# A change to a kernel

A Trainium2 kernel in raw Bass. Each change is traced through the code before it is run; then its result is given, and at the end why.

## The inputs

From the reference program:

~~~python
D_MODEL = 1024
BATCH = 1
SEQ = 512
DEPTH = 1
HEAD_DIM = 128
N_HEADS = D_MODEL // HEAD_DIM
GDN_HEADS = N_HEADS // 2
NSA_HEADS = N_HEADS - GDN_HEADS
GDN_WIDTH = GDN_HEADS * HEAD_DIM
NSA_WIDTH = NSA_HEADS * HEAD_DIM
GDN_CONV = 4
GDN_CHUNK = 64
CMP_BLOCK = 32
CMP_STRIDE = 16
SEL_BLOCK = 64
N_SELECT = 16
WINDOW = 512
Q_BLOCK = 128
D_FF = 2816
FFN_CONV = 3
N_GATES = 3
IN_SPLITS = (GDN_WIDTH, GDN_WIDTH, GDN_WIDTH, GDN_WIDTH, GDN_HEADS, GDN_HEADS,
             NSA_WIDTH, HEAD_DIM, HEAD_DIM, HEAD_DIM, HEAD_DIM, HEAD_DIM, HEAD_DIM,
             N_GATES * NSA_HEADS)
N_IN = 4 * GDN_WIDTH + 2 * GDN_HEADS + NSA_WIDTH + 6 * HEAD_DIM + N_GATES * NSA_HEADS
EPS = 1e-6
NEG_INF = -1e30
FORCE_BONUS = 1e4
CHUNK = 64
N_META = 16
META_PAD = (CHUNK - N_META % CHUNK) % CHUNK
RMS_EPS = 1e-6
GLA_HEADS = 4
GLA_DK = D_MODEL // 8
GLA_DV = D_MODEL // 4
GLA_GATE_RANK = 16
GLA_GATE_NORM = 16.0
GLA_QK = GLA_HEADS * GLA_DK
GLA_VW = GLA_HEADS * GLA_DV
def setup_inputs(seed=0):
    out = dict(first_inputs(seed))
    for name, value in second_inputs(seed + 1).items():
        if name != "x":
            out[name + "_2"] = value
    return out
def setup_inputs(seed=0):
    import zlib
    import numpy as np
    out = dict(_drawn_inputs(seed))
    spreads = {}
    factors = {'norm1_w': 4.274,
     'gdn_out_norm_w': 5.154,
     'nsa_q_norm_w': 8.0,
     'nsa_k_norm_cmp': 29.367,
     'nsa_k_norm_slc': 8.0,
     'nsa_k_norm_win': 8.0,
     'cmp_k_pos': 8.0,
     'cmp_v_pos': 61.259,
     'norm2_w': 3.692,
     'ffn_conv_b': 3.82,
     'gla_b_gate_2': 2.83,
     'gla_norm_w_2': 98.561,
     'ssd_d_2': 200.0,
     'ssd_norm_w_2': 182.304,
     'ln_final_w_2': 22.825,
     'ln_mix_w_2': 3.583,
     'ssd_conv_b_2': 32.753,
     'ln_ffn_w_2': 64.0}
    for name, (base, spread) in spreads.items():
        noise = np.random.default_rng([zlib.crc32(name.encode()), seed]).standard_normal(out[name].shape)
        drawn = base * np.exp(spread * noise) if base else spread * noise
        out[name] = __import__('jax').numpy.asarray(drawn.astype(out[name].dtype))
    for name, factor in factors.items():
        out[name] = (out[name] * factor).astype(out[name].dtype)
    return out
~~~

## The kernel

This version passes the check below. Parts that the changes do not touch are left out, as marked.

~~~python
import concourse.bass as bass
from concourse import mybir
from contextlib import ExitStack
# ... lines 4 to 9 stand in the diff
M, A_, S_ = ALU.mult, ALU.add, ALU.subtract
NEG = -1e30
EPS = 1e-6
class Mark:
    def __init__(self, name, sem, base):
        self.name, self.sem, self.base = name, sem, base
class Line:
    def __init__(self, e):
        self.e, self.met, self.sent, self.end = e, {}, {}, None
    def wait_ge(self, mark, v):
        v += mark.base
        if v > self.met.get(mark.sem.name, 0):
            self.e.wait_ge(mark.sem, v)
            self.met[mark.sem.name] = v
    def then_inc(self, ins, mark):
        ins.then_inc(mark.sem, 1)
        self.sent[mark.name] = self.sent.get(mark.name, 0) + 1
        self.end = (mark, self.sent[mark.name])
    def settle(self):
        self.wait_ge(*self.end)
CHAINS = [
    [("ada_w", 2), ("w1", 24), ("at_s", 48), ("kV_mm", 3), ("ff", 68), ("qk_mm", 12), ("glo_mm", 2), ("vt_mm", 16),
     ("gk_t", 4), ("up_mm", 8), ("dt_mm", 1), ("x_mm", 48), ("gb_mm", 8), ("usk", 12), ("us", 8), ("w2", 8),
     ("wq_mm", 16), ("u_t", 128), ("v_mm", 63), ("vd", 8)],
    [("ada", 22), ("G_mm", 5), ("vm_mm", 4), ("gkd_mm", 4), ("t_mm", 16), ("ijw_mm", 3)],
    [("cmp_h", 4), ("tm_mm", 5), ("g0_mm", 26), ("co_mm", 4), ("gS0_mm", 4), ("dt_c", 2), ("dt_e", 1), ("z_mm", 32),
     ("ab_mm", 96)],
    [("u_mm", 15), ("at_t", 48), ("go_mm", 4), ("gat_mm", 4), ("tM_mm", 4)],
    [("u_all", 15), ("g1_mm", 26), ("wS_mm", 3), ("ga_mm", 16), ("tB_mm", 4)],
    [("me_mm", 1), ("cmp2", 2), ("dc_mm", 2), ("g2_mm", 26), ("go_all", 4), ("gS_mm", 16), ("tBm_mm", 4)],
    [("at_pv", 16), ("go_mm2", 8), ("ss_mm", 32)],
    [("g3_mm", 26), ("gsq_mm", 4), ("cb_mm", 4)],
    [("gall", 4), ("sg_mm", 16)],
    [("scv", 1), ("st_sq", 40)],
    [("hi", 32), ("sco", 16), ("ge_u", 128)],
    [("sc_end", 9), ("wex", 4), ("ph", 64)],
    [("cvs", 12), ("dc_a", 4), ("at_ex", 48), ("c_o", 4), ("fs", 22), ("qk_a", 4), ("vt", 16), ("ga", 16), ("pj_x",
     48), ("gbs", 8), ("mh", 8), ("stg", 96)],
    [("hid", 2), ("me_a", 2), ("g0_sc", 5), ("go_sq", 4), ("fhi", 22), ("gln", 2), ("ge", 8), ("oh", 8), ("dt_x",
     3), ("pj_z", 32)],
    [("me_sq", 1), ("u_sq", 15), ("at_pt", 48), ("go_rt", 4), ("ge_x", 4), ("cv2s", 24)],
    [("u_sr", 5), ("g1_sc", 5), ("go_hi", 4), ("gk_x", 4), ("pj_t", 16)],
    [("w1a", 10), ("g0_ex", 1), ("g2_sc", 5), ("go_c", 8), ("pj_tM", 4)],
    [("at_hi", 16), ("gsq", 8), ("pj_tB", 4)],
    [("g1_ex", 1), ("g3_sc", 5), ("grt", 4), ("pj_tBm", 4)],
    [("g2_ex", 1), ("g3_ex", 1), ("sga", 16)],
    [("ve", 1216), ("fin", 8)],
    [("ada_sum", 22), ("go_rc", 4), ("r1", 8), ("fc", 44), ("qk_v", 8), ("glo", 2), ("G", 5), ("vm", 4), ("om", 8), ("up", 8), ("raw0", 2), ("dt_v", 2), ("ctm", 8), ("gm", 8), ("r2", 8), ("pq", 16), ("seld", 8),
     ("gw", 64), ("fr", 8)],
    [("mods", 1), ("nq", 32), ("wdf", 4), ("pl", 64)],
    [("h", 32), ("wsel", 4)],
    [("ve_end", 9), ("ijw", 3)],
    [("w1v", 2), ("blk", 2), ("u_rc", 5), ("at_mx", 48), ("state", 3), ("go_lo", 4), ("fg", 22), ("gcum", 1),
     ("gkn", 4), ("ol", 8), ("cv2", 24), ("ml", 8), ("ab", 96)],
    [("cv", 12), ("tm", 5), ("at_p", 48), ("c_vn", 3), ("flo", 22), ("ge_d", 4), ("dt_av", 1), ("xe", 32)],
    [("u_fin", 15), ("at_lo", 16), ("go_m", 4), ("rd", 16), ("gk_d", 4), ("ss", 32)],
    [("me_v", 2), ("kc", 2), ("me_h", 1), ("g0_dv", 21), ("ge_n", 4), ("pj_cb", 4)],
    [("dc_v", 3), ("g1_dv", 21), ("gk_c", 4), ("xd", 32)],
    [("g2_dv", 21), ("gkd", 4), ("yi", 16)],
    [("g3_dv", 21), ("gS0", 4), ("yp", 16)],
    [("g2_rd", 1), ("g3_rd", 1), ("gat", 4), ("yv", 16)],
    [("gS", 28), ("mrc", 4)],
    [("grc", 4), ("dgd", 4)],
    [("grs", 4), ("yl", 16)],
]
class Sems:
    def __init__(self, nc, ctx):
        self.made = {}
        for row in CHAINS:
            sem, base = ctx.enter_context(nc.semaphore(row[0][0])), 0
            for name, n in row:
                self.made[name] = Mark(name, sem, base)
                base += n
        self.nc, self.ctx = nc, ctx
    def __call__(self, name):
        if name not in self.made:
            self.made[name] = Mark(name, self.ctx.enter_context(self.nc.semaphore(name)), 0)
        return self.made[name]
def weave(*gens):
    gens = [[g, n, 0.0] for g, n in gens]
    while gens:
        for x in list(gens):
# ... lines 92 to 108 left out
def ts(e, out, a, s1, op0, s2=None, op1=None):
    if op1 is None:
        return e.tensor_scalar(out, a, s1, None, op0)
    return e.tensor_scalar(out, a, s1, s2, op0, op1)
def stt(e, out, a, x, b, op0, op1):
    return e.scalar_tensor_tensor(out=out, in0=a, scalar=x, in1=b, op0=op0, op1=op1)
def bc(ap, n):
    a = ap.unsqueeze(2)
    return a.to_broadcast([a.shape[0], a.shape[1], n])
def rep(ap, n):
    a = ap.unsqueeze(1)
    return a.to_broadcast([a.shape[0], n, a.shape[2]])
def flat(ap):
    return ap.rearrange("p a b -> p (a b)")
def quad(ap):
    return ap.rearrange("p (a b) -> p a b", a=4)
CONST = {}
GT = 128
ND = 512 - GT
def const_array():
    import numpy as np
    CONST.clear()
# ... lines 131 to 148 left out
    parts.append(("iota", np.broadcast_to(i, (128, 128))))
    off = 0
    for name, a in parts:
        CONST[name] = (off, a.shape[1])
        off += a.shape[1]
# ... lines 154 to 212 left out
def _build(nc, D, ctx):
    s = Sems(nc, ctx)
    def sb(name, shape, dt=F32, c=ctx):
        return c.enter_context(nc.sbuf_tensor(name, shape, dt))
    cst = sb("cst", [128, D["consts"].shape[1]])
    C = {k: cst[:, o:o + n] for k, (o, n) in CONST.items()}
    cols = sb("cols", [128, D["cols"].shape[1]])
# ... lines 220 to 239 left out
    ident = C["ident"]
# ... lines 241 to 258 left out
    with ExitStack() as ar:
# ... lines 260 to 280 left out
        with ExitStack() as a2:
# ... lines 282 to 285 left out
            PC = sb("PC", [32, 128], F32, a2)
# ... lines 287 to 302 left out
    with ExitStack() as ar:
        oT = sb("oT", [128, 8, 512], F32, ar)
        qk = sb("qk", [128, 8, 512], F32, ar)
        with ExitStack() as am:
# ... lines 307 to 311 left out
            msk = sb("msk", [128, 1024], U32, am)
# ... lines 313 to 326 left out
    lt, ltm = flat(oT[:, 0:4, :]), oT[:, 4, 0:64]
    g2w = oT[0:16, 5, :]
    glo = flat(oT[:, 6:8, :])[0:16, 0:528]
# ... lines 330 to 359 left out
            CTg = sb("CTg", [128, 528], F32, a2)
        gsb = sb("gsb", [128, 8, 512], F32, ar)
        with ExitStack() as a2:
            y23 = [sb(f"y23_{j}", [128, 2, 512], R32, a2) for j in range(2)]
        x2 = sb("x2", [128, 8, 512], F32, ar)
        ysl = [sb(f"ysl{j}", [128, 2, 512], R32, ar) for j in range(3)]
        ya2 = sb("ya2", [128, 8, 512], F32, ar)
        mt = [sb(f"mt{j}", [128, 512], F32, ar) for j in range(3)]
        nb[3] = norm_bufs(3, ar)
        sb("up_to_raw", [128, 1532], F32, ar)
        ysl = [sb(f"ysl{j}", [128, 2, 512], R32, ar) for j in range(3, 6)] + ysl
    dtx, al2, xsm = xd[:, 0:160], flat(sg[:, :, :])[:, 0:256], flat(dg[:, :, :])[0:16, :]
    with ExitStack() as ar:
        sb("choice_lists", [128, 8192], F32, ar)
        pqT = sb("pqT", [128, 16, 512], F32, ar)
        sall = sb("sall", [128, 4, 16, 128], F32, ar)
    IN_SALL = {0: 0, 1: 1, 2: 3, 3: 2}
    gsel = sb("gsel", [128, 2, 128], U32)
    with ExitStack() as ar:
        s_ = sb("s_", [128, 16, 128], F32, ar)
        sr = sb("sr", [128, 256], F32, ar)
        top = sb("top", [128, 16, 16], F32, ar)
        tix = sb("tix", [128, 16, 16], U32, ar)
        sel = sb("sel", [128, 3, 128], F32, ar)
        red8 = sb("red8", [128, 2, 8], F32, ar)
        tops = [top, cols[:, 0:256].rearrange("p (n k) -> p n k", n=16), top, top]
        tixs = [tix, cst[:, 256:512].bitcast(U32).rearrange("p (n k) -> p n k", n=16), tix, tix]
        Ah = [sb(f"Ah{j}", [128, 4, 128], F32, ar) for j in range(2)]
        Bh = [sb(f"Bh{j}", [128, 4, 128], F32, ar) for j in range(2)]
        ub = [sb(f"ub{j}", [128, 1024], F32, ar) for j in range(2)]
        stage = [sb(f"stage{j}", [128, 128, 64], F32, ar) for j in range(2)]
        gst = [sb(f"gst{j}", [128, ND], F32, ar) for j in range(2)]
# ... lines 392 to 401 stand in the diff
        sb("past_choice", [128, 656], F32, ar)
        sb("ub_kept", [128, 2048], F32, ar)
        ph = [sb(f"ph{j}", [128, 2, ND], R32, ar) for j in range(2)]
        pl = [sb(f"pl{j}", [128, 2, ND], R32, ar) for j in range(2)]
        with ExitStack() as a2:
            ub += [sb(f"ub{j}", [128, 1024], F32, a2) for j in range(2, 6)]
        x3 = sb("x3", [128, 8, 512], F32, ar)
        acc = sb("acc", [128, 1024], F32, ar)
        gwt = sb("gwt", [128, 128], F32, ar)
        fin = sb("fin", [128, 8, 512], F32, ar)
        sb("past_rows", [128, 2048], F32, ar)
        nb[4] = norm_bufs(4, ar)
    plan = _plan()
    SLOT = {(n, i): k for k, (n, i, _, _) in enumerate(plan)}
    PART = {}
    for k, e in enumerate(plan):
        if e[3]:
            PART[k] = len(PART)
    WHOLE = {q: k for k, q in PART.items()}
    freed, used = {}, {}
    def load(y, k):
        name, i, n, parts = plan[k]
        if k >= 4:
            if k - 4 in PART:
                y.wait_ge(s("parts"), PART[k - 4] + 1)
            else:
                y.wait_ge(*freed[k - 4])
        y.e.dma_start(ring[k % 4][:, 0:n], D[name][i][:, 0:n]).then_inc(s(f"ring{k % 4}").sem, 16)
    def loads(y, name, lo, hi):
        for i in range(lo, hi):
            load(y, SLOT[name, i] + 4)
# ... lines 433 to 464 left out
    def end_sc(a):
        a.then_inc(a.e.activation(dots[:, 0:1], C["ones"][:, 0:1], ACT.Copy), s("sc_end"))
# ... lines 467 to 471 left out
    def mm(p, out, pairs, start=True, stop=True, check=True):
        for i, (l, r) in enumerate(pairs):
            ins = p.e.matmul(out, l, r, start=start and i == 0, stop=stop and i == len(pairs) - 1,
                             skip_group_check=not check)
        return ins
    def mm3(p, out, pairs, start=True, stop=True, check=True):
        each = []
        for (ah, al), (bh, bl) in pairs:
            each += [(ah, bh), (ah, bl), (al, bh)]
        return mm(p, out, each, start, stop, check)
    def tr(p, out, in_):
        k = in_.shape[0]
# ... lines 484 to 495 left out
    def dense(p, name, n0, n1, per, kt, rhs, ready, place, free, sem, v0, s0=0):
        for i in range(n0 // per, n1 // per):
            w = tiles(take(p, name, s0 + i), per, kt)
            if i == 0 and ready is not None:
# ... lines 500 to 502 left out
                for k in range(kt):
                    p.wait_ge(*ready(k))
                    for a in range(per):
                        ins = mm3(p, place(a), [(w(a, k), rhs(k))], k == 0, k == kt - 1)
# ... lines 507 to 509 left out
            else:
                for a in range(per):
# ... lines 512 to 514 left out
                    p.then_inc(mm3(p, place(n), [(w(a, k), rhs(k)) for k in range(kt)]), sem)
# ... lines 516 to 520 left out
    def column_sums(p, out, sq, start, stop=True):
        for j in range(4):
            ins = p.e.matmul(out[:, j:j + 1], sq[:, 128 * j:128 * j + 128], C["ones"][:, 0:1], start=start and j == 0,
                             stop=stop, skip_group_check=True)
        return ins
    def on_all_rows(p, out, r):
        for j in range(4):
            ins = p.e.matmul(out[:, 128 * j:128 * j + 128], r[:, j:j + 1].to_broadcast([128, 128]), ident, start=j == 0,
# ... lines 529 to 559 left out
    def norm_table(a):
        a.then_inc(a.e.activation(dots[:, 0:1], C["ones"][:, 0:1], ACT.Sqrt), s("sc"))
# ... lines 562 to 573 left out
    def norm_roots(a, i, src):
# ... lines 575 to 579 left out
        a.then_inc(a.e.activation(dots[:, 0:1], C["ones"][:, 0:1], ACT.Sqrt), s("sc"))
# ... lines 581 to 591 left out
    def norm_mean(v, i):
        nr = nb[i][2]
        v.wait_ge(s("st_mm"), 8 + i)
        v.then_inc(ts(v.e, nr[:, :], sum_bank(i)[:, 0:4], 1.0 / 1024, M, EPS, A_), s("ve"))
        v.settle()
        v.then_inc(v.e.reciprocal(nr[:, :], nr[:, :]), s("st_rc"))
    def norm_ve(v, i, src, wcol, shift=None, out=None):
        nt, nq, nr = nb[i]
        def lower(k):
# ... lines 601 to 604 left out
            else:
                ins = stt(v.e, hl[:, k, 16:528], nq[k % 3][:, :], shift[:, k:k + 1], hi, A_, S_)
            v.then_inc(ins, s("h"))
        v.wait_ge(s("st_all"), i + 1)
        for k in range(8):
            if out is not None:
                v.then_inc(stt(v.e, out[:, k, :], src[:, k, :], wcol[:, k:k + 1], bank[6][:, :], M, M), s("fin"))
# ... lines 612 to 614 left out
            v.then_inc(stt(v.e, nq[k % 3][:, :], src[:, k, :], wcol[:, k:k + 1], bank[6][:, :], M, M), s("nq"))
# ... lines 616 to 622 left out
    ada_at = {i: n + 1 for n, i in enumerate(x for x in range(24) if x not in WHOLE_ADA)}
    def ada_ve(v, i, k0, k1):
# ... lines 625 to 629 left out
        for k in range(k0, k1):
            if k == 0:
                ins = ts(v.e, out, w[:, 0, :], scv[:, 0:1], M)
            else:
                v.settle()
                ins = stt(v.e, out, w[:, k, :], scv[:, k:k + 1], out, M, A_)
            v.then_inc(ins, s("ada_sum") if k == 7 else s("ve"))
        gone("ada", i, s("ada_sum"), ada_at[i])
    def ada_pe(p, i):
        p.wait_ge(s("ada_sum"), ada_at[i])
        for j in range(2):
            c = 2 * i + j
            ins = mm(p, pm[:, c:c + 1], [(mod_acc(i)[:, 128 * j:128 * j + 128], C["ones"][:, 0:1])], check=False)
# ... lines 643 to 661 left out
    def first_sc(a):
        a.e.dma_start(cols[:, :], D["cols"]).then_inc(s("cols").sem, 16)
        a.e.dma_start(cst[:, :], D["consts"]).then_inc(s("consts").sem, 16)
# ... lines 665 to 674 left out
    def first_ve(v):
# ... lines 676 to 686 left out
        v.then_inc(stt(v.e, scl[:, 0:8], modc[:, 8:16], 1.0, cc["norm1"], A_, M), s("mods"))
# ... lines 688 to 701 left out
    def units_pe(p, x):
# ... lines 703 to 705 left out
        for j in range(lo, hi):
            T, c = unit[j][0].shape[1], 4 * (j - lo)
# ... lines 708 to 710 left out
            else:
                ins = p.e.matmul(bank[7][0:T, c:c + 1], rs[j % 4][:, 0:T], C["ones"][:, 0:1], start=True, stop=True)
            p.then_inc(ins, s("u_mm"))
    def units_all(p, x):
        lo, hi = UNITS[x]
        p.wait_ge(s("u_sr"), x + 1)
        for j in range(lo, hi):
            T, c = unit[j][0].shape[1], 4 * (j - lo)
# ... lines 719 to 722 left out
            else:
                ins = p.e.matmul(bank[4 + j % 3][:, 0:T], ur[0:T, c:c + 1].to_broadcast([T, 128]), ident[0:T, 0:T],
                                 start=True, stop=True)
            p.then_inc(ins, s("u_all"))
    def units_square(a, x):
        for j in range(*UNITS[x]):
# ... lines 729 to 731 left out
            a.then_inc(a.e.activation(rs[j % 4][:, 0:src.shape[1]], src, ACT.Square), s("u_sq"))
    def units_at(x):
        lo, hi = UNITS[x]
        T = unit[lo][0].shape[1]
# ... lines 736 to 740 left out
    def units_mean(v, x):
# ... lines 742 to 745 left out
        v.then_inc(ts(v.e, ur[r, c], bank[7][r, c], f, M, EPS, A_), s("ve"))
        v.settle()
        v.then_inc(v.e.reciprocal(ur[r, c], ur[r, c]), s("u_rc"))
    def units_scale(v, x):
        for j in range(*UNITS[x]):
            src, _, fac = unit[j]
            v.wait_ge(s("u_all"), j + 1)
            v.then_inc(stt(v.e, src, src, fac, bank[4 + j % 3][:, 0:src.shape[1]], M, M), s("u_fin"))
# ... lines 754 to 772 left out
    def blocks_ve(v, c):
# ... lines 774 to 778 left out
        v.then_inc(v.e.tensor_tensor(blk[:, 0:16, :], src[:, :, 0:31], bc(pos[:, 0:16], 31), A_), s("ve"))
        v.then_inc(v.e.tensor_tensor(blk[:, 16:32, :], src[:, :, 1:32], bc(pos[:, 16:32], 31), A_), s("blk"))
# ... lines 781 to 784 left out
    def decay_pe(p):
        g16 = flat(sm["g"][:, :, :])
        p.wait_ge(s("dc_v"), 2)
        p.wait_ge(s("kc"), 2)
        p.then_inc(mm(p, bank[3][:, 0:16], [(C["upper"], g16)], check=False), s("dc_mm"))
        p.then_inc(mm(p, bank[3][:, 16:32], [(C["ones"], g16)], check=False), s("dc_mm"))
# ... lines 791 to 808 left out
    def decay_ve(v):
# ... lines 810 to 812 left out
        v.then_inc(ts(v.e, nA[:, :], nA[:, :], -1.0, M), s("ve"))
        v.then_inc(v.e.tensor_tensor(u, gA, rep(cc["dtb1"], 4), A_), s("dc_v"))
        yield
        v.wait_ge(s("dc_a"), 2)
        v.then_inc(stt(v.e, u, u, 0.0, sm["v"][:, :, :], ALU.max, A_), s("ve"))
        v.settle()
        v.then_inc(v.e.tensor_tensor(g, u, rep(nA[:, :], 4), M), s("dc_v"))
        yield
        v.wait_ge(s("dc_mm"), 2)
        v.then_inc(v.e.tensor_copy(flat(sm["gc"][:, :, :]), bank[3][:, 0:16]), s("ve"))
        v.then_inc(v.e.tensor_copy(flat(sm["gt"][:, :, :]), bank[3][:, 16:32]), s("ve"))
# ... lines 824 to 830 left out
    def meta_pe(p):
        p.wait_ge(s("me_sq"), 1)
        for k in range(8):
            ins = p.e.matmul(bank[7][:, 64:80], C["ones"], nmt[:, k, :], start=k == 0, stop=k == 7, skip_group_check=True)
# ... lines 835 to 841 left out
    def meta_mean(v):
        v.wait_ge(s("me_mm"), 1)
        v.then_inc(ts(v.e, rst2[:, :], bank[7][:, 64:80], 1.0 / 1024, M, EPS, A_), s("ve"))
        v.settle()
        v.then_inc(v.e.reciprocal(rst2[:, :], rst2[:, :]), s("me_v"))
    def meta_scale(v):
        v.wait_ge(s("me_a"), 1)
        for k in range(8):
            ins = stt(v.e, q16[:, k, :], mT[:, k, :], cc["lnmix"][:, k:k + 1], rst2[:, :], M, M)
# ... lines 851 to 855 left out
    def win1_pe(p):
        for n in dense(p, "win1", 0, 24, 2, 8, hk, h_ready(0), lambda n: bank[n % 3][:, :],
# ... lines 858 to 871 left out
            for x, at in enumerate((8, 12, 17, 19, 22)):
                if n == at:
# ... lines 874 to 876 left out
                if n == at + 2:
# ... lines 878 to 952 left out
    def win1_ve(v):
# ... lines 954 to 960 left out
        for n in range(2, 14):
# ... lines 962 to 966 left out
            v.then_inc(ts(v.e, c[:, :], ps[:, :], w[:, 3:4], M), s("ve"))
            for d in (1, 2, 3):
                v.settle()
                v.then_inc(stt(v.e, c[:, d:512], ps[:, 0:512 - d], w[:, 3 - d:4 - d], c[:, d:512], M, A_),
# ... lines 971 to 1020 left out
    for l_ in range(1, 7):
        LANE += [f"Y{l_}", f"X{l_}", f"XT{l_}"] if l_ < 6 else [f"Y{l_}", f"XT{l_}"]
# ... lines 1023 to 1030 left out
    def chunk(j):
        kbe, kd, AT, XT, Y = lanes[j]
        c = slice(128 * j, 128 * j + 128)
        return dict(kbe=kbe, kd=kd, AT=AT, XT=XT, Y=Y, dtm=Y, egb=XT, btb=AT, wT=Y, u=AT, V=kbe if j else AT,
                    q=qkv[:, 0:4, c], k=qkv[:, 4:8, c], v=qkv[:, 8:12, c], X=qkv[:, 4:8, c], aT=mix[:, 0:4, c],
                    out=qkv[:, 0:4, c])
    def four(p, ps, fn):
        for h in range(4):
            for n_, (l, r) in enumerate(fn(h)):
# ... lines 1040 to 1046 left out
    def lane_pe(p, j):
# ... lines 1048 to 1050 left out
        for i, what in enumerate(LANE):
# ... lines 1052 to 1057 left out
            elif what == "g":
                ins = four(p, ps, lambda h: [(sm["g"][:, j, h:h + 1].to_broadcast([128, 128]), C["upper"])])
            elif what == "beta":
                ins = four(p, ps, lambda h: [(sm["beta"][:, j, h:h + 1].to_broadcast([128, 128]), ident)])
# ... lines 1062 to 1068 left out
            elif what[0] == "Y":
                ins = four(p, ps, lambda h: [(t["AT"][:, h, :], t["X"][:, h, :])])
            elif what[0:2] == "XT":
                ins = four(p, ps, lambda h: [(t["Y"][:, h, :], t["XT"][:, h, :])])
            elif what[0] == "X":
# ... lines 1074 to 1079 left out
    def lane_sc(a, j):
        t, sc = chunk(j), s(f"g{j}_sc")
        ps = quad(bank[j][:, :])
        def by_head(out, by, last):
            for h in range(4):
                ins = a.e.activation(out[:, h, :], ps[:, h, :], ACT.Copy, scale=sm[by][:, j, h:h + 1])
# ... lines 1086 to 1088 left out
        for i, what in enumerate(LANE):
# ... lines 1090 to 1103 left out
            elif what == "X0":
                a.then_inc(a.e.activation(t["X"], ps, ACT.Copy), sc)
# ... lines 1106 to 1109 left out
    def lane_ve(v, j):
        t, dv = chunk(j), s(f"g{j}_dv")
        ps = quad(bank[j][:, :])
        tt = v.e.tensor_tensor
        AT, XT, Y, X = t["AT"][:, :, :], t["XT"][:, :, :], t["Y"][:, :, :], t["X"]
        for _ in range(j):
            yield
        for i, what in enumerate(LANE):
# ... lines 1118 to 1123 left out
            if what == "v":
                v.then_inc(tt(t["v"], ps, bc(sm["beta"][:, j, :], 128), M), dv)
            elif what == "beta":
                v.then_inc(tt(AT, ps, Y, M), dv)
                v.then_inc(tt(Y, Y, rep(C["upper"], 4), M), s("ve"))
# ... lines 1129 to 1131 left out
            elif what == "qk":
# ... lines 1133 to 1135 left out
                v.then_inc(tt(XT, AT, rep(C["lvl0"], 4), M), s("ve"))
                v.settle()
                v.then_inc(tt(XT, rep(ident, 4), XT, S_), s(f"g{j}_rd"))
            elif what[0] == "Y":
                v.then_inc(tt(Y, ps, rep(C["lvl" + what[1]], 4), M), dv)
            elif what[0:2] == "XT":
                v.then_inc(tt(XT, XT, ps, S_), dv)
            else:
                v.then_inc(tt(X, X, ps, S_), dv)
# ... lines 1145 to 1147 left out
    CHAIN_AT = {x: n for n, x in enumerate(CHAIN) if x}
    def chain_pe(p):
        lanes_read(p)
        for at in CHAIN:
            yield
            if at is None:
                continue
            what, mt = at
# ... lines 1156 to 1171 left out
            elif what == "norm":
# ... lines 1173 to 1175 left out
                p.then_inc(column_sums(p, bank[3], flat(t["XT"][:, :, :]), True), s("go_mm"))
# ... lines 1177 to 1198 left out
    def chain_sc(a):
        for n in range(len(CHAIN)):
# ... lines 1201 to 1203 left out
            for mt in range(4):
                t, at = chunk(mt), CHAIN_AT["norm", mt]
# ... lines 1206 to 1210 left out
                if n == at + 1:
# ... lines 1212 to 1216 left out
    def chain_ve(v):
        tt = v.e.tensor_tensor
        for n, step in enumerate(CHAIN):
# ... lines 1220 to 1222 left out
            for mt in range(4):
                t, at = chunk(mt), CHAIN_AT["norm", mt]
# ... lines 1225 to 1228 left out
                elif step == ("kV", mt):
# ... lines 1230 to 1233 left out
                    else:
                        v.wait_ge(s("co_mm"), mt)
                        v.settle()
                        for h in range(4):
                            ins = stt(v.e, S1[:, h, :], S0[:, h, :], sm["gl"][:, mt, h:h + 1], ps[:, h, :], M, A_)
                        v.then_inc(ins, s("state"))
                if n == at:
                    r = gor[:, mt, :]
                    v.wait_ge(s("go_mm"), mt + 1)
                    v.then_inc(ts(v.e, r, bank[3][:, 0:4], 1 / 128, M, EPS, A_), s("ve"))
                    v.settle()
                    v.then_inc(v.e.reciprocal(r, r), s("go_rc"))
                if n == CHAIN_AT["all", mt]:
                    v.wait_ge(s("go_all"), mt + 1)
                    v.wait_ge(s("gzl"), 16)
                    v.then_inc(stt(v.e, t["out"], t["out"], cc["gdnn"], quad(bank[3][:, :]), M, M), s("ve"))
# ... lines 1250 to 1271 left out
    def attn_pe(p):
        for n in range(51):
            if n < 48:
# ... lines 1275 to 1280 left out
                if br == 0:
                    ins = p.e.matmul(ps[:, 0:31], ident, C["cmpadd"][:, 31 * mt:31 * mt + 31], start=False, stop=True,
                                     skip_group_check=True)
                else:
                    ins = p.e.matmul(ps[:, L - 128:L], ident, C["causal"], start=False, stop=True, skip_group_check=True)
# ... lines 1286 to 1298 left out
            if n >= 5 and n % 3 == 2:
# ... lines 1300 to 1307 left out
                pairs = [(vcmp[0:31, :], PC[0:31, 0:128])]
                pairs += [(tm[:, j, 128 * b:128 * b + 128], PT[b][:, 128 * j:128 * j + 128])
                          for b in range(2) for j in range(mt + 1)]
                p.then_inc(mm(p, pm[:, 128:256], pairs, check=False), s("at_pv"))
# ... lines 1312 to 1342 left out
    def attn_ve(v):
# ... lines 1344 to 1348 left out
        for n in range(51):
            if n < 48:
                ps, s4 = bank[4 + n % 2], st[:, n % 8, :]
                v.wait_ge(s("at_s"), n + 1)
                v.then_inc(v.e.tensor_reduce(s4[:, 0:1], ps[:, 0:span_of(n)], AX.X, ALU.max), s("ve"))
                v.settle()
                v.then_inc(ts(v.e, s4[:, 1:2], s4[:, 0:1], -1e25, ALU.max, -SCL, M), s("at_mx"))
            if 1 <= n < 49:
# ... lines 1357 to 1360 left out
                v.then_inc(ts(v.e, s4[:, 3:4], s4[:, 2:3], 1e-30, ALU.max, gates[:, mt, 3 * h + br:3 * h + br + 1], M),
# ... lines 1362 to 1365 left out
                if br == 0:
                    ins = stt(v.e, P[:, 0:31], P[:, 0:31], s4[:, 3:4], C["cmpmul"][:, 31 * mt:31 * mt + 31], M, M)
                else:
                    ins = ts(v.e, P[:, 0:L], P[:, 0:L], s4[:, 3:4], M)
# ... lines 1370 to 1386 left out
    def mixer_ve(v):
# ... lines 1388 to 1394 left out
        v.then_inc(stt(v.e, scl[:, 8:16], modc[:, 32:40], 1.0, cc["norm2"], A_, M), s("ve"))
# ... lines 1396 to 1405 left out
    def ffn_pe(p):
        place, free = ff_place(0)
# ... lines 1408 to 1411 left out
        for n in range(2):
            mm3(p, place(n), [(w(n, k), hk(k)) for k in range(4, 8)], stop=False)
        p.wait_ge(s("go_lo"), 4)
        for n in range(2):
            p.then_inc(mm3(p, place(n), [(w(n, k), hk(k)) for k in range(4)], start=False), s("ff"))
        gone("wout1", 0, s("ff"), 2)
        arrive(p, 3)
        run(dense(p, "wout1", 2, 8, 2, 8, hk, None, place, free, s("ff"), 0))
        norm_pe(p, 1)
        for half in range(2):
            z0 = 8 + 30 * half
            place, free = ff_place(z0)
            run(dense(p, "wup", 0, 22, 2, 8, hk, None if half else h_ready(1), place, free, s("ff"), z0, 11 * half))
            place, free = ff_place(z0 + 22)
            run(dense(p, "wdn", 0, 8, 1, 11, fh, lambda k: (s("flo"), 11 * half + k + 1), place, free,
# ... lines 1427 to 1468 left out
    def res_ve(v, z, n, gate, sem):
        v.wait_ge(s("ff"), z + 1)
        v.then_inc(stt(v.e, x1[:, n, :], bank[z % 6][:, :], modc[:, gate + n:gate + n + 1], x1[:, n, :], M, A_), sem)
    def ffn_ve(v):
# ... lines 1473 to 1482 left out
        for half in range(2):
            for n in range(22):
# ... lines 1485 to 1489 left out
                v.then_inc(ts(v.e, c[:, :], ps[:, :], w[:, 2:3], M, w[:, 3:4], A_), s("ve"))
                v.settle()
                v.then_inc(stt(v.e, c[:, 1:512], ps[:, 0:511], w[:, 1:2], c[:, 1:512], M, A_), s("ve"))
                v.settle()
                v.then_inc(stt(v.e, c[:, 2:512], ps[:, 0:510], w[:, 0:1], c[:, 2:512], M, A_), s("fc"))
# ... lines 1495 to 1589 left out
    def gla_in_ve(v):
# ... lines 1591 to 1597 left out
                v.then_inc(v.e.tensor_copy(km[:, n - 4, :], ps[:, 0:16]), s("ve"))
# ... lines 1599 to 1608 left out
        for h in range(4):
            v.wait_ge(s("G_mm"), h + 1)
            v.then_inc(ts(v.e, G[:, h, :], bank[4 + h % 2][:, :], cc["bgate"][:, h:h + 1], A_), s("G"))
        v.wait_ge(s("G_mm"), 5)
        for h in range(4):
            ins = ts(v.e, Gm[:, h, :], bank[7][:, 256 + 16 * h:272 + 16 * h], cc["bgate"][:, h:h + 1], A_)
# ... lines 1615 to 1628 left out
    def logs_sc(a):
        a.wait_ge(s("xsp"), 16)
        a.wait_ge(s("G"), 5)
        parts = ((lt, flat(G[:, :, :])), (ltm, flat(Gm[:, :, :])))
# ... lines 1633 to 1640 left out
    def logs_ve(v):
        parts = ((lt, flat(G[:, :, :])), (ltm, flat(Gm[:, :, :])))
        v.wait_ge(s("gln"), 2)
        for l, z in parts:
            v.then_inc(stt(v.e, l, z, 0.0, l, ALU.min, S_), s("ve"))
        v.settle()
        for l, z in parts:
            v.then_inc(ts(v.e, l, l, 1 / 16, M), s("ve"))
        v.settle()
        for h in range(4):
            v.then_inc(v.e.tensor_tensor_scan(G[:, h, :], C["notfirst"], lt[:, 512 * h:512 * h + 512], 0.0, M, A_),
                       s("ve"))
        for h in range(4):
            ins = v.e.tensor_tensor_scan(Gm[:, h, :], C["ones"][:, 0:16], ltm[:, 16 * h:16 * h + 16], 0.0, M, A_)
# ... lines 1655 to 1671 left out
    def gprep_ve(v, h):
        tt = v.e.tensor_tensor
# ... lines 1674 to 1685 left out
        v.then_inc(v.e.tensor_copy(glg[h % 2][:, :].unsqueeze(2), by8(eG)[:, :, 63:64]), s("ve"))
        v.settle()
        v.then_inc(tt(by8(eN), Gh3[:, :, 63:64].to_broadcast([128, 8, 64]), Gh3, S_), s("ge_d"))
        if h:
            v.wait_ge(s("gk_t"), h)
        v.then_inc(ts(v.e, kdm[:, :], Gm[:, h, :], Gm[:, h, 15:16], S_, -1.0, M), s("gk_d"))
# ... lines 1692 to 1821 left out
    def gscan_ve(v):
        def scan(h, c2):
            v.wait_ge(s("gS_mm"), 4 * h + c2 + 1)
            for c in range(2 * c2, min(2 * c2 + 2, 7)):
                v.settle()
                v.then_inc(stt(v.e, Sg[:, c + 1, :], Sg[:, c, :], glg[h % 2][:, c:c + 1],
                               bank[c2 % 2][:, 256 * (c % 2):256 * (c % 2) + 256], M, A_), s("gS"))
        v.wait_ge(s("msk"), 16)
        for h in range(5):
# ... lines 1831 to 1835 left out
            if here:
                v.wait_ge(s("gkd_mm"), h + 1)
                v.then_inc(ts(v.e, kdt[:, 0, :], bank[2][:, :], C["col01"][:, 0:1], M), s("ve"))
                v.then_inc(ts(v.e, kdt[:, 1, :], bank[2][:, :], C["col01"][:, 1:2], M), s("gkd"))
# ... lines 1840 to 1860 left out
            if h:
# ... lines 1862 to 1864 left out
                v.then_inc(ts(v.e, glr[:, :], bank[5][:, 0:4], 1 / 256, M, EPS, A_), s("ve"))
# ... lines 1866 to 1879 left out
            if h:
                v.wait_ge(s("gall"), h)
                for dv in range(2):
                    o = oT[:, 2 * b + dv, :]
                    ins = stt(v.e, o, o, cc["glan"][:, dv:dv + 1], bank[5][:, :], M, M)
# ... lines 1885 to 1970 left out
    for g_ in range(4):
        for i_, piece in enumerate((("xs2", 2 * g_), ("xs2", 2 * g_ + 1), ("bc2", g_), ("z2", 2 * g_), ("z2", 2 * g_ + 1))):
# ... lines 1973 to 1975 left out
    def project_pe(p, T):
# ... lines 1977 to 1984 left out
        if T == 6:
            p.wait_ge(s("up"), 8)
            p.wait_ge(s("dt_av"), 1)
            p.then_inc(mm(p, bank[3][:, 0:160], [(C["cum64"], flat(av[:, :, :]))], check=False), s("dt_c"))
            p.then_inc(mm(p, bank[3][:, 160:320], [(C["same64"], flat(av[:, :, :]))], start=False, check=False), s("dt_c"))
            p.then_inc(mm(p, bank[5][:, 0:256], [(C["ones"], al2)]), s("dt_e"))
# ... lines 1991 to 2089 left out
    def decays_sc(a, T):
# ... lines 2091 to 2105 left out
        if T == 9:
            a.wait_ge(s("dt_e"), 1)
            a.then_inc(a.e.activation(flat(eal[:, :, :]), bank[5][:, 0:256], ACT.Exp), s("dt_x"))
# ... lines 2109 to 2131 left out
    def project_ve(v, T):
        tt = v.e.tensor_tensor
        decays_ve(v, T)
        g, i = T // 20, T % 20
        if T < 80 and 3 <= i <= 13 and i % 2:
# ... lines 2137 to 2149 left out
            v.then_inc(ts(v.e, o, r[:, 3:531], w[:, 3:4], M, w[:, 4:5], A_), s("ve"))
            for d in (1, 2, 3):
                v.settle()
                v.then_inc(stt(v.e, o, r[:, 3 - d:531 - d], w[:, 3 - d:4 - d], o, M, A_), s("ve") if d < 3 else s("cv2"))
# ... lines 2154 to 2158 left out
        if 20 <= T <= 80 and i == 0:
            v.wait_ge(s("cb_mm"), g)
            v.then_inc(tt(sets[(g - 1) % 2]["cb"][:, :, :], quad(bank[2][:, :]), rep(C["same64"], 4), M), s("pj_cb"))
    def decays_ve(v, T):
        tt = v.e.tensor_tensor
        x = dtx.rearrange("p (a b) -> p a b", a=5)
        a2 = al2.rearrange("p (a b) -> p a b", a=4)
        if T == 1:
# ... lines 2167 to 2170 left out
            v.then_inc(tt(dtt[:, 0:4, :], bank[4][:, 0:128].rearrange("p (a b) -> p a b", a=4), rep(cc["dtb2"], 4), A_),
                       s("ve"))
            v.then_inc(tt(dtt[0:16, 4, :], bank[4][0:16, 128:160], cc["dtb2"][0:16, :], A_), s("dt_v"))
        if T == 4:
            v.wait_ge(s("dt_x"), 2)
            v.then_inc(stt(v.e, dtt[:, :, :], dtt[:, :, :], 0.0, x, ALU.max, A_), s("ve"))
            v.then_inc(ts(v.e, eac[:, 1, :], eac[:, 0, :], -1.0, M), s("ve"))
            v.settle()
            v.then_inc(tt(av[:, 0:4, :], dtt[:, 0:4, :], rep(eac[:, 1, :], 4), M), s("ve"))
            v.then_inc(tt(av[0:16, 4, :], dtt[0:16, 4, :], eac[0:16, 1, :], M), s("ve"))
            v.settle()
            v.then_inc(ts(v.e, a2[:, :, 0:32], av[:, 0:4, :], C["col01"][:, 0:1], M), s("ve"))
            v.then_inc(ts(v.e, a2[:, :, 32:64], av[:, 0:4, :], C["col01"][:, 1:2], M), s("dt_av"))
        if T == 7:
            v.wait_ge(s("dt_c"), 2)
            v.then_inc(v.e.tensor_copy(flat(ac[:, :, :]), bank[3][:, 0:160]), s("ve"))
            v.settle()
            v.then_inc(ts(v.e, nac[:, :, :], ac[:, 0:4, :], -1.0, M), s("ve"))
            v.then_inc(tt(dtx, bank[3][:, 160:320], flat(ac[:, :, :]), S_), s("dt_v"))
        if T == 10:
# ... lines 2191 to 2194 left out
            v.then_inc(ts(v.e, t8[:, :, 0, :], x[:, 0:4, :], C["col01"][:, 0:1], M), s("ve"))
            v.then_inc(ts(v.e, t8[:, :, 1, :], x[:, 0:4, :], C["col01"][:, 1:2], M), s("ve"))
            v.then_inc(v.e.tensor_copy(te[:, 8, :], x[:, 4, :]), s("ve"))
    def scan_pe(p, t, o):
# ... lines 2199 to 2217 left out
        elif o == 0:
# ... lines 2219 to 2224 left out
            for q in range(2):
                for h in range(4):
                    hx = 8 * g + 4 * q + h
                    ins = mm(p, bank[3 + q][:, 128 * h:128 * h + 128],
                             [(av[:, j, hx:hx + 1].to_broadcast([128, 128]), C["cum64"])], start=h == 0, check=False)
# ... lines 2230 to 2295 left out
    def scan_ve(v, t, o):
# ... lines 2297 to 2299 left out
        tt = v.e.tensor_tensor
        def add(c):
# ... lines 2302 to 2305 left out
            v.then_inc(tt(by_h(s1), by_h(s0), bc(eal[:, c, hs], 64), M), s("ve"))
# ... lines 2307 to 2309 left out
        def weigh(c):
            if 8 * g + c >= 1:
                v.wait_ge(s("ss_mm"), 8 * g + c)
            v.then_inc(tt(by_h(xe[(c + 1) % 2][:, :]), by_h(xsg[:, j, :]), bc(te[:, c, hs], 64), M), s("xe"))
        if o == -3 and j == 0:
# ... lines 2315 to 2318 left out
            v.then_inc(tt(by_h(xe[0][0:16, :]), by_h(xsm), bc(te[0:16, 8, hs], 64), M), s("xe"))
# ... lines 2320 to 2331 left out
        elif o == 2:
            v.then_inc(tt(by_h(xd[:, :]), by_h(xsg[:, j, :]), bc(dtt[:, j, hs], 64), M), s("ve"))
            for q in range(2):
                half = sg[:, 4 * q:4 * q + 4, :]
                v.wait_ge(s("sge"), 2 * t + q + 1)
                v.then_inc(tt(half, half, rep(cb[:, j, :], 4), M), s("xd"))
        elif o == 3:
            v.wait_ge(s("pi_mm"), 8 * g + 2 * j + 2)
            v.then_inc(tt(by_h(yt[:, :]), by_h(bank[6][:, :]), bc(eac[:, j, hs], 64), M), s("yi"))
            if t:
                v.wait_ge(s("msq"), t)
            v.then_inc(tt(by_h(zt[:, :]), by_h(xsg[:, j, :]), bc(cc["dsk"][:, hs], 64), M), s("ve"))
# ... lines 2344 to 2354 left out
        elif o == 6 and j == 3:
            v.wait_ge(s("msq"), t + 1)
            m = ms[:, 16 + 4 * g:20 + 4 * g]
            v.then_inc(ts(v.e, m, ms[:, 4 * g:4 * g + 4], 1 / 512, M, EPS, A_), s("ve"))
            v.settle()
            v.then_inc(v.e.reciprocal(m, m), s("mrc"))
        elif o == 7 and j == 3:
# ... lines 2362 to 2364 left out
            v.then_inc(tt(dg[:, :, :], rep(ident, 4), bc(ms[:, 32 + 4 * g:36 + 4 * g], 128), M), s("dgd"))
        elif j == 3 and fin_at(g, o):
            for n in fin_at(g, o):
                y = fin_place(g, n)
                v.wait_ge(s("yo"), 4 * g + n + 1)
                v.then_inc(stt(v.e, y[:, 1, :], fin_bank(g, n)[:, :], cc["ssdn"][:, 4 * g + n:4 * g + n + 1],
# ... lines 2371 to 2456 left out
        tt = v.e.tensor_tensor
# ... lines 2458 to 2487 left out
    def score_part(p, n):
# ... lines 2489 to 2493 left out
        for j in range(4):
            x = IN_SALL[j]
            ins = mm(p, bank[4 + n % 4][:, 128 * x:128 * x + 128], [(pqT[:, n, 128 * j:128 * j + 128], s_[:, n, :])],
# ... lines 2497 to 2502 left out
                score_part(p, n - 2)
        score_part(p, 14)
        score_part(p, 15)
    def score_sc(a):
        arrive(a, 8)
        for n in range(16):
            if n >= 2 and n % 2 == 0:
                next_high(a, "wq", n // 2 - 1)
            if n >= 2:
                scores_sc(a, n - 2)
        next_high(a, "wq", 7)
        scores_sc(a, 14)
        scores_sc(a, 15)
        a.wait_ge(s("xsp"), 32)
        end_sc(a)
    def scores_sc(a, n):
        a.wait_ge(s("sco_mm"), n + 1)
        a.then_inc(a.e.activation(sall[:, :, n, :], quad(bank[4 + n % 4][:, :]), ACT.Copy), s("sco"))
    def top16(v, vals, idx, src, scratch):
        v.settle()
        v.then_inc(v.e.max(vals[:, 0:8], src), s("ve"))
        v.settle()
        v.then_inc(v.e.max_index(idx[:, 0:8], vals[:, 0:8], src), s("ve"))
        v.then_inc(v.e.match_replace(scratch, vals[:, 0:8], src, -3e38), s("ve"))
        v.settle()
        v.then_inc(v.e.max(vals[:, 8:16], scratch), s("ve"))
        v.settle()
        v.then_inc(v.e.max_index(idx[:, 8:16], vals[:, 8:16], scratch), s("ve"))
    def early_ve(v, n):
        v.wait_ge(s("sco"), n + 1)
        for j in range(2):
# ... lines 2534 to 2539 stand in the diff
            if n % 2:
                next_low(v, "wq", n // 2)
            if n >= 3:
                early_ve(v, n - 3)
        for n in range(13, 16):
            early_ve(v, n)
        end_ve(v)
    EARLY = 2
    def top_idle(j):
        for _ in range((11 if j >= EARLY else 0) + 1 + 8 + 1 + 6 + 1):
            yield
    def top_sc(a, j):
        w3 = sel[:, 2, :].rearrange("p (h k) -> p h k", h=8)
        for _ in range((11 if j >= EARLY else 0) + 1 + 8 + 1 + 6):
            yield
        a.wait_ge(s("wdf"), j + 1)
        a.then_inc(a.e.activation(w3, w3, ACT.Exp), s("wex"))
        yield
    def top_ve(v, j):
        tt = v.e.tensor_tensor
        top, tix = tops[j], tixs[j]
        if j >= EARLY:
            for _ in range(3):
                yield
            v.wait_ge(s("sload"), 16 * (j - EARLY + 1))
            for n in range(16):
                top16(v, top[:, n, :], tix[:, n, :], s_[:, n, :], sr[:, 0:128])
                if n % 2:
                    yield
        v.settle()
# ... lines 2570 to 2604 stand in the diff
        v.wait_ge(s("wex"), j + 1)
        v.then_inc(v.e.tensor_reduce(red8[:, 0, :], w3, AX.X, A_), s("ve"))
        v.settle()
        v.then_inc(v.e.reciprocal(red8[:, 1, :], red8[:, 0, :]), s("ve"))
        v.settle()
        v.then_inc(tt(w3, w3, bc(red8[:, 1, :], 16), M), s("wsel"))
        if j == 0:
            v.then_inc(stt(v.e, gsel[:, 0, :], sel[:, 0, :], 128.0, sel[:, 1, :], M, A_), s("gsel"))
            v.wait_ge(s("wsel"), 1)
            v.then_inc(v.e.tensor_copy(gsel[:, 1, :].bitcast(F32), sel[:, 2, :]), s("gsel"))
        yield
    def top_sy(y, j):
        if j >= EARLY:
            y.wait_ge(s("seld"), 2 * j)
            y.wait_ge(s(f"ssp{j % 2}"), 16)
            y.e.dma_start(s_[:, :, :], sd_[j].rearrange("p (a b) -> p a b", a=16)).then_inc(s("sload").sem, 16)
        yield from top_idle(j)
    def quads(j):
        return [(32 * j + q - 32, q) for q in range(32)]
    WST = 192, 192
    def hot_pe(p, j):
        yield
        yield
        p.wait_ge(s("wsel"), j + 1)
        if j == 1:
            p.wait_ge(s("hT"), 2)
        else:
            p.wait_ge(s("ijw"), j - 1)
        for c in range(3):
            ins = tr(p, bank[4][:, 128 * c:128 * c + 128], sel[:, c, :])
        p.then_inc(ins, s("ijw_mm"))
        yield
# ... lines 2637 to 2648 left out
    def hot_sc(a, j):
# ... lines 2650 to 2654 left out
        for t, q in quads(j):
            b, place = t // 16, stage[t // 16 % 2]
# ... lines 2657 to 2659 left out
            a.then_inc(a.e.activation(place[:, :, 4 * (q % 16):4 * (q % 16) + 4].rearrange("p j t -> p t j"),
# ... lines 2661 to 2663 left out
    def hot_ve(v, j):
# ... lines 2665 to 2669 left out
        v.then_inc(v.e.tensor_copy(ijw, bank[4][:, 0:384].rearrange("p (c k) -> p c k", c=3)), s("ijw"))
        v.settle()
        for t, q in quads(j):
            if t >= 2:
                v.wait_ge(s("ab_mm"), t - 1)
            v.e.tensor_tensor(Bh[t % 2][:, :, :], rep(C["iota"], 4), bc(ijw[:, 1, 4 * q:4 * q + 4], 128), ALU.is_equal)
            for z in range(4):
                k = 4 * q + z
                ins = v.e.tensor_scalar(Ah[t % 2][:, z, :], C["iota"], ijw[:, 0, k:k + 1], ijw[:, 2, k:k + 1],
                                        ALU.is_equal, M)
# ... lines 2680 to 2700 left out
    def choose(turn, top, hot, rows, start):
        yield from turn
        yield from top(0)
        yield from top(1)
        yield from weave((hot(1), 1), (top(2), 0.75), (rows(ROWS[0], ROWS[1]), 0.4))
        yield from weave((hot(2), 1), (top(3), 0.75), (rows(ROWS[1], ROWS[2]), 0.4))
# ... lines 2707 to 2809 left out
    def turn_pe(p):
        p.wait_ge(s("sco"), 14)
        for x in range(2):
            for k in range(4 * x, 4 * x + 4):
                for n_, h_ in enumerate((hh, hl)):
# ... lines 2815 to 2843 left out
    def gather_ve(v, n):
# ... lines 2845 to 2859 left out
        if m == 0:
            v.then_inc(ts(v.e, acc[:, :], u, gwt[:, 0:1], M), s("gd"))
        else:
            v.wait_ge(s("gd"), n)
            v.then_inc(stt(v.e, acc[:, :], u, gwt[:, m:m + 1], acc[:, :], M, A_), s("gd"))
# ... lines 2865 to 2926 left out
    def v_ve(v):
# ... lines 2928 to 2942 left out
        norm_ve(v, 4, x3, cc["lnfin"], out=fin)
    def v_sy(y):
# ... lines 2945 to 2951 left out
        for d in range(8):
            y.wait_ge(s("fin"), d + 1)
            y.e.dma_start(D["out"][:, d, :], fin[:, d, :]).then_inc(s("out").sem, 16)
# ... lines 2955 to 2991 left out
    def sync(e):
# ... lines 2993 to 3077 left out
        y.e.dma_start(s_[:, :, :], D["subk"][0].rearrange("p (a n) -> p a n", a=16)).then_inc(s("subk").sem, 16)
# ... lines 3079 to 3082 left out
        for j in (2, 3):
            y.e.dma_start(sd_[j], flat(sall[:, IN_SALL[j], :, :])).then_inc(s(f"ssp{j % 2}").sem, 16)
# ... lines 3085 to 3096 left out
def _layout(I):
    import numpy as np
    f = {k: np.asarray(v) for k, v in I.items()}
    g = {k: (v[0] if v.shape[0] == 1 else v) for k, v in f.items()}
    def fm(W, per):
        K, N = W.shape
        a = W.reshape(K // 128, 128, N // 128 // per, per, 128)
        return np.ascontiguousarray(a.transpose(2, 1, 3, 0, 4)).reshape(N // 128 // per, 128, -1)
    def tmj(W, n):
        K, N = W.shape
# ... lines 3107 to 3173 left out
    for name, a in parts:
        COLS[name] = (off, a.shape[1])
        off += a.shape[1]
# ... lines 3177 to 3181 left out
def kernel(**inputs):
# ... lines 3183 to 3188 left out
    D = {}
    for name, a in arrays.items():
        D[name] = nc.dram_tensor("in_" + name, a.shape, _mybir.dt.from_np(a.dtype), kind="ExternalInput").ap()
    D["out"] = nc.dram_tensor("out_0", (128, 8, 512), _mybir.dt.float32, kind="ExternalOutput").ap()
# ... lines 3193 to 3196 left out
~~~

## The check

Each version is built for the chip and then run in the instruction-level simulator with its race detector on. The run must end, and the outputs must be finite and agree with the reference within bounds. A version can fail by a data race, a semaphore race, a deadlock, NaN or inf, wrong values, a read of memory that it has not written, or a refusal by the build. The simulator fills memory that was never written with NaN and refuses most reads of bytes that still belong to an earlier tile.

## Change 1, to the kernel above

~~~diff
--- before.py
+++ after.py
@@ -4,6 +4,7 @@
 F32 = mybir.dt.float32
 R32 = mybir.dt.float32r
 U32 = mybir.dt.uint32
+B16 = mybir.dt.bfloat16
 ALU = mybir.AluOpType
 ACT = mybir.ActivationFunctionType
 AX = mybir.AxisListType
@@ -392,10 +393,14 @@
         dot = sb("dot", [128, 128], F32, ar)
     by_h8 = lambda ap: ap.rearrange("p (h k) -> p h k", h=8)
     spare = hlu[:, :, 16:16 + GT]
-    ijw, paf = spare[:, 0:3, :], spare[:, 3:5, :]
-    best, pix, pa = by_h8(spare[:, 5, :]), by_h8(spare[:, 6, :].bitcast(U32)), by_h8(spare[:, 7, :].bitcast(U32))
+    ijw = spare[:, 0:3, :]
+    paf = [spare[:, 3 + c, 0:64].bitcast(B16) for c in range(2)]
+    best, pix = by_h8(spare[:, 5, :]), by_h8(spare[:, 6, :].bitcast(U32))
     hT = hhu[:, :, 16:16 + GT]
-    cand = eq = s_[:, :, :].rearrange("p (h x) k -> p h (x k)", h=8)
+    cand = flat(s_[:, 0:7, :]).rearrange("p (h c) -> p h c", h=8)
+    digit = [by_h8(s_[:, 8 + x, :].bitcast(U32)) for x in range(4)]
+    eq = flat(s_[:, 0:8, :]).bitcast(B16).rearrange("p (a n) -> p a n", a=16)
+    place = cst[:, CONST["lvl0"][0]:CONST["lvl0"][0] + 1024].bitcast(B16).rearrange("p (a n) -> p a n", a=16)
     with ExitStack() as ar:
         gv = [sb(f"gv{j}", [128, 2, ND], F32, ar) for j in range(3)]
         wv = [sb(f"wv{j}", [128, 6, 2, 64], F32, ar) for j in range(3)]
@@ -2534,6 +2539,7 @@
             top16(v, tops[j][:, n, :], tixs[j][:, n, :], sall[:, IN_SALL[j], n, :], sr[:, 0:128])
     def score_ve(v):
         arrive(v, 8)
+        v.then_inc(v.e.tensor_copy(place, bc(C["iota"][:, 0:16], 128)), s("ve"))
         for n in range(16):
             v.wait_ge(s("wq_mm"), n + 1)
             v.then_inc(v.e.tensor_copy(pqT[:, n, :], bank[n % 4][:, :]), s("pq"))
@@ -2570,35 +2576,46 @@
         if j == 0:
             v.wait_ge(s("hT_mm"), 2)
         pairs = top[:, :, :].rearrange("p (h c) k -> p h c k", c=2)
-        v.then_inc(tt(cand[:, :, :].rearrange("p h (a b) -> p h a b", a=16),
-                      pairs[:, :, 0, :].unsqueeze(3).to_broadcast([128, 8, 16, 16]),
-                      pairs[:, :, 1, :].unsqueeze(2).to_broadcast([128, 8, 16, 16]), A_), s("ve"))
+        for a0, a1, nb_, at in ((0, 4, 16, 0), (4, 16, 4, 64)):
+            shape = [128, 8, a1 - a0, nb_]
+            v.then_inc(tt(cand[:, :, at:at + (a1 - a0) * nb_].rearrange("p h (a b) -> p h a b", b=nb_),
+                          pairs[:, :, 0, a0:a1].unsqueeze(3).to_broadcast(shape),
+                          pairs[:, :, 1, 0:nb_].unsqueeze(2).to_broadcast(shape), A_), s("ve"))
         v.settle()
-        v.then_inc(v.e.tensor_copy(top[:, :, :], tix[:, :, :]), s("ve"))
+        keys = flat(top[:, 0:8, :]).bitcast(B16)[:, 0:256].rearrange("p (c a h) -> p c a h", c=2, a=16)
+        for c in range(2):
+            v.then_inc(v.e.tensor_copy(keys[:, c].rearrange("p a h -> p h a"),
+                                       tix[:, :, :].rearrange("p (h c) k -> p h c k", c=2)[:, :, c, :]), s("ve"))
         yield
         for h in range(8):
-            top16(v, best[:, h, :], pix[:, h, :], cand[:, h, :], sr[:, :])
-            yield
-        for x, (op, by) in enumerate(((ALU.logical_shift_right, 4), (ALU.bitwise_and, 15))):
-            v.settle()
-            v.then_inc(ts(v.e, pa[:, :, :], pix[:, :, :], by, op), s("ve"))
-            v.settle()
-            v.then_inc(v.e.tensor_copy(paf[:, x, :], flat(pa[:, :, :])), s("ve"))
+            top16(v, best[:, h, :], pix[:, h, :], cand[:, h, :], sr[:, 0:112])
+            yield
+        v.settle()
+        for x, (op, by) in enumerate(((ALU.logical_shift_right, 4), (ALU.logical_shift_right, 2), (ALU.bitwise_and, 12),
+                                      (ALU.bitwise_and, 3))):
+            v.then_inc(ts(v.e, digit[x], pix[:, :, :], by, op), s("ve"))
+        v.settle()
+        by_kh = lambda ap: ap.rearrange("p (k h) -> p h k", h=8)
+        v.then_inc(stt(v.e, by_kh(paf[0]), digit[1], -12.0, digit[0], A_, ALU.max), s("ve"))
+        v.then_inc(stt(v.e, digit[2].bitcast(F32), pix[:, :, :], 64.0, digit[2], ALU.is_lt, M), s("ve"))
+        v.settle()
+        v.then_inc(tt(by_kh(paf[1]), digit[2].bitcast(F32), digit[3], A_), s("ve"))
         yield
         for c in range(2):
             v.settle()
-            places = eq[:, :, :].rearrange("p h (k a) -> p (h k) a", a=16)
-            v.then_inc(tt(places, bc(paf[:, c, :], 16), rep(C["iota"][:, 0:16], 128), ALU.is_equal), s("ve"))
+            v.then_inc(tt(eq, rep(paf[c], 16), place, ALU.is_equal), s("ve"))
             yield
             v.settle()
-            e4 = eq[:, :, :].rearrange("p h (k a) -> p h k a", k=16)
-            v.then_inc(tt(e4, e4, pairs[:, :, c, :].unsqueeze(2).to_broadcast([128, 8, 16, 16]), M), s("ve"))
-            yield
+            e4 = eq.rearrange("p a (k h) -> p a k h", h=8)
+            v.then_inc(tt(e4, e4, keys[:, c].unsqueeze(2).to_broadcast([128, 16, 16, 8]), M), s("ve"))
+            yield
+            for n in (8, 4, 2):
+                v.settle()
+                v.then_inc(tt(eq[:, 0:n, :], eq[:, 0:n, :], eq[:, n:2 * n, :], A_), s("ve"))
             if j >= 2 and c == 0:
                 v.wait_ge(s("ijw_mm"), j - 1)
             v.settle()
-            v.then_inc(v.e.tensor_reduce(sel[:, c, :], eq[:, :, :].rearrange("p h (k a) -> p (h k) a", a=16), AX.X, A_),
-                       s("seld"))
+            v.then_inc(tt(by_h8(sel[:, c, :]), by_kh(eq[:, 0, :]), by_kh(eq[:, 1, :]), A_), s("seld"))
             yield
         w3 = sel[:, 2, :].rearrange("p (h k) -> p h k", h=8)
         v.then_inc(tt(w3, best[:, :, :], best[:, :, 0:1].to_broadcast([128, 8, 16]), S_), s("wdf"))
~~~

### Trace

1. The diff in order.
- `B16` is added as a dtype name.
- `paf` becomes two bf16 views of 64 fp32 columns each in `spare` rows 3 and 4; `pa` (row 7) goes. `cand` becomes 8×112 over `s_` rows 0 to 6, `digit` takes rows 8 to 11, `eq` is bf16 [128,16,128] over rows 0 to 7, and `place` is bf16 [128,16,128] over 1024 fp32 columns of `cst` from `lvl0`.
- `score_ve` gains one copy into `place`, incrementing `ve`.
- `top_ve`: two candidate adds, two key copies, four digit operations, three operations that form `paf`, a comparison, a product and a tree of adds per `c`. Nearly all increment `ve`; the last add per `c` increments `seld`.
- `CHAINS` is not in the diff.

2. Are the reduced candidates enough? Entry (a, b) of two sorted lists has at least (a+1)(b+1)−1 entries not below it. Rank 16 needs (a+1)(b+1) ≤ 16. For a = 4, b ≤ 2, so four columns suffice from a = 4 on. Sizes: 4·16 = 64 and 12·4 = 48, together 112; 8·112 = 896 = 7·128. The set is sufficient, and `sr[:, 0:112]` has the matching width.

3. Does the decoding agree? For pix = 0: max(0−12, 0) = 0 and 0+0. For pix = 63: max(15−12, 3) = 3 and 12+3 = 15. For pix = 64: max(16−12, 4) = 4, and 0·(64&12)+0 = 0. For pix = 111: max(27−12, 6) = 15 and 3. The decoding is right. Shifts and masks run uint32 to uint32; the Trainium skill says that bit operations are exact on the raw lane, and the small integers in the later fp32 arithmetic are below 2^24.

4. Does bf16 lose a key? Keys are 0 to 127 and places 0 to 15; eight significant bits hold them. Only one `a` matches per column, so every tree add has at most one nonzero term. The tree runs n = 8, 4, 2, then the final add of `eq[:, 0, :]` and `eq[:, 1, :]`: 16 rows are covered. It uses `tensor_tensor`, not a bf16 `tensor_reduce`.

5. Shapes. `keys`: 8·16 fp32 = 128 words = 256 bf16 = 2·16·8. `keys[:, c].unsqueeze(2)` is [128,16,1,8], broadcast to [128,16,16,8], against `e4` of (a, k, h). `rep(paf[c], 16)` is [128,16,128], like `place`. All operands are in SBUF on VectorE. These fit.

6. Could the keys overwrite `top` while the adds still read it? `v.settle()` stands between the adds and the copies. `cand` lies under `eq`, but the last `top16` is followed by `v.settle()` before the digits, and further settles precede the `eq` write. The reload of `s_` waits `y.wait_ge(s("seld"), 2 * j)`; each `j` still gives two `seld`, the second after all reads of `digit` and settled tree steps. That ordering holds.

7. Does `place` destroy a live constant? The array list is left out, so what the eighth block of 128 columns holds cannot be stated. The printed `lvl` reads are in `lane_ve`, far ahead of `score_ve`. Nothing is concluded here.

8. Do the yields keep step? Before: 1 after the keys, 8 in the sorts, 1 after the digits, 3 per `c`. After: the same 1 + 8 + 1 + 6. `top_idle` and `top_sc` remain aligned.

9. What does the number of `ve` increments mean? The row is `[("ve", 1216), ("fin", 8)]`, and `Sems` does `self.made[name] = Mark(name, sem, base)` with `base += n`. So `ve` and `fin` share one semaphore: `ve` has base 0 and `fin` has base 1216. `wait_ge` adds `mark.base`, while `then_inc` adds only 1 to the shared semaphore. The base therefore has to equal the number of `ve` increments made.

10. Old count per `j` in the changed block: candidates 1, copy 1, `pa`/`paf` 4, comparison and product 2·2 = 4; 10, aside from the unchanged sorts of 8·5. New count: candidates 2, keys 2, digits 4, `paf` steps 3, per `c` 1 + 1 + 3 = 5, so 10; total 21. The gain is 11 per `j`, 44 for four `j`, plus 1 in `score_ve`: 45.

11. Was 1216 perhaps only a ceiling? If the old total were lower, `y.wait_ge(s("fin"), 8)` would need 1224 and never get it, since `fin` has eight increments (`for k in range(8)`). If it were higher, the first output wait would be satisfied ahead of the first `fin` write. The passing version fits exactly 1216. Could hidden lines clear the semaphore? `Line.met` records absolute values and is never lowered in the printed class. Printed groups also add to that order: sorts 320 + 160, `ada_ve` about 22·7 = 154, FFN 88, the second convolution 72, and more from attention and scans. 1216 reads as a whole-program total, now 1261.

12. Follow the output. `v_sy` does `y.wait_ge(s("fin"), d + 1)` and then a DMA from `fin[:, d, :]`. For d = 0 the threshold is 1217; for d = 4, 1221; for d = 7, 1224. The shared semaphore now reaches 1224 by `ve` increments alone, with 37 `ve` increments still to come. The final norm itself supplies only a few of them: `norm_mean` prints one. So the thresholds are passed before `norm_ve(v, 4, x3, ..., out=fin)` writes anything.

13. Does something else order these DMAs after the writes? Lines 2945 to 2951 are left out, but the printed wait directly before the DMA is the one meant to prove each slice, and DMA issue on another queue is not ordered with VectorE. The true first `fin` write now raises the semaphore to 1262. The DMA read of `fin[:, 0, :]` and the VectorE write into it are left unordered.

14. Does `settle` hang with the larger count? `ve` waits use `sent + 0`, so values above 1216 are still met by real increments. A wait through the `fin` base would be too low, not too high. No deadlock comes from this.

15. Which form comes first? All increments on the semaphore come from VectorE in queue order, so the wait is met by a definite increment, only the wrong one; that is less a semaphore race than a lost ordering. The early DMA may also see unwritten or old bytes in `fin`, which would show as an uninitialised read or NaN. The certain consequence is the unordered pair, output DMA read against VectorE write. The arithmetic of the new selection is sound; the forecast is a data race on `fin`, with an unwritten read next and a semaphore race after it.

Verdict before the run: it fails with a data race (chance of passing: 5 in 100).

### Result

The version read memory that it had not written, or went out of bounds.

~~~text
RuntimeError: Attempt to read data for sbuf tensor fin (id: 255) accessed memory that's potentially conflicting with
  - stage1 (line 217, 
~~~

## Trying a fix

Steps 9 to 12 found it: the message's `fin` (id 255), over bytes conflicting with `stage1`, fits the output DMA reading before its write, because `("ve", 1216)` left `fin` a stale base. The message is cut after line 217. A repair can supply base 1261.

~~~diff
--- before.py
+++ after.py
@@ -55,5 +55,5 @@
     [("g1_ex", 1), ("g3_sc", 5), ("grt", 4), ("pj_tBm", 4)],
     [("g2_ex", 1), ("g3_ex", 1), ("sga", 16)],
-    [("ve", 1216), ("fin", 8)],
+    [("ve", 1261), ("fin", 8)],
     [("ada_sum", 22), ("go_rc", 4), ("r1", 8), ("fc", 44), ("qk_v", 8), ("glo", 2), ("G", 5), ("vm", 4), ("om", 8), ("up", 8), ("raw0", 2), ("dt_v", 2), ("ctm", 8), ("gm", 8), ("r2", 8), ("pq", 16), ("seld", 8),
      ("gw", 64), ("fr", 8)],
~~~

With base 1261 the waits for `fin` become 1262 to 1269, and each is met only by the matching `fin` increment. The count is the new risk: one too many would deadlock the last wait, one too few would release a slice early. The gain of 11 for each of four `j`, plus one copy, rests on printed lines. What remains is whether `place` covers a constant still in use, which the early stop could have hidden. Chance of passing: 88 in 100.

The patched version passed the check.

The run confirms 1261 as the base: the refused read of `fin` is gone, no deadlock follows, and the outputs agree; the patched version was not run on a chip. The patch cures the fault, since each output wait again counts a `fin` write. It adds no wait and gives up no part of the change. The gain of 45 is counted from printed lines, but that the old total was exactly 1216 rests on left-out lines and on the passing runs. The open point on `place` is settled for the simulator only; no other printed total needs mending.

## Why change 1 failed

The rule comes from the code: a mark that follows others on one semaphore needs a base that covers every increment of theirs that can come before its own, and that is no larger than their whole count. A base equal to that whole count meets both. While `ve` made exactly 1216, no output wait could be met without its `fin` write, and that alone protected these lines.

The refusal of bytes that still belong to an earlier tile comes from the check. A chip would be harmed too (not run): the one printed DMA per slice would copy old bytes to `out`, and no printed line copies the slice again.

The trace in hindsight. Step 15 went wrong, in "the forecast is a data race on `fin`, with an unwritten read next". Steps 9 to 12 had the cause and the right 45, and step 15 itself mentioned "unwritten or old bytes", but ranked them second without asking which the check meets first.

The printed code showed it: when 1217 is reached, 44 `ve` increments are still to come, and `fin` has no write yet. `fin` is allocated in a later `ExitStack` than `stage`, so its bytes may be those of an earlier tile, and the check refuses such a read when it happens, before any write could form the race. Step 13, "left unordered", is true but describes a pair whose second half comes later.

To carry over. When a change adds or removes increments of a mark that shares a semaphore with a later one, recount the earlier mark's total against its number in `CHAINS`. A number left too high can leave a later wait unmet; one left too low can let it pass early. If a later wait is then met before the first write of its buffer, and the read behind it also comes before that write and is one that the check refuses, forecast the refused read ahead of the race with that write.
